# A change to a kernel

A Trainium2 kernel in Tile for eight cores. Each change is traced through the code before it is run; then its result is given, and at the end why.

## The inputs

From the reference program:

~~~python
D_MODEL = 1024
BATCH = 1
SEQ = 1024
DEPTH = 1
GRID_W = 64
CTX_LEN = 256
D_A = D_MODEL
SGU_GROUPS = 8
SGU_GROUP_DIM = D_A // SGU_GROUPS
SGU_CHUNK = 128
D_B = D_MODEL
HGRN_HEAD_DIM = 128
HGRN_HEADS = D_B // HGRN_HEAD_DIM
HGRN_CHUNK = 64
D_FF = 2816
CONV_W = 3
N_MOD = 6
RMS_EPS = 1e-6
LN_EPS = 1e-5
IN_SPLITS = (D_B, 2 * D_B, 3 * D_B, 4 * D_B, 4 * D_B + D_A, 4 * D_B + 2 * D_A, 5 * D_B + 2 * D_A, 5 * D_B + 2 * D_A + D_MODEL)
D_IN = 5 * D_B + 2 * D_A + 2 * D_MODEL
kernel_name = 'hybrid_sgu_hgrn2_convffn_prefix_dit'
_first_inputs = setup_float32
_narrow_inputs = setup_float32
~~~

The reference program's inputs, by name, type and shape, before any split over the cores:

~~~text
x: bfloat16 [1, 1024, 1024]
c: bfloat16 [1, 1024]
ctx: bfloat16 [1, 256, 1024]
c_ctx: bfloat16 [1024]
ada_w: bfloat16 [1, 1024, 6144]
ada_b: bfloat16 [1, 6144]
norm1_w: bfloat16 [1, 1024]
w_in: bfloat16 [1, 1024, 9216]
sgu_ln_w: bfloat16 [1, 1024]
sgu_ln_b: bfloat16 [1, 1024]
sgu_w: bfloat16 [1, 8, 128, 128]
sgu_b: bfloat16 [1, 8, 128]
hgrn_lower_bounds: bfloat16 [1, 2048]
hgrn_norm_w: bfloat16 [1, 128]
w_branch_a: bfloat16 [1, 1024, 1024]
w_branch_b: bfloat16 [1, 1024, 1024]
w_out: bfloat16 [1, 1024, 1024]
norm2_w: bfloat16 [1, 1024]
ffn_w_up: bfloat16 [1, 1024, 5632]
ffn_conv_w: bfloat16 [1, 3, 3, 2816]
ffn_conv_b: bfloat16 [1, 2816]
ffn_w_down: bfloat16 [1, 2816, 1024]
final_norm_w: bfloat16 [1024]
~~~

## The kernel

This version passes the check below. Parts that the changes do not touch are left out, as marked.

~~~python
import concourse.bass as bass
import concourse.tile as tile
from concourse import mybir
BF = mybir.dt.bfloat16
F32 = mybir.dt.float32
U16 = mybir.dt.uint16
ALU = mybir.AluOpType
ACT = mybir.ActivationFunctionType
AX = mybir.AxisListType
ALL8 = ("core_a", "core_b", "hbm")
GROUPS = [list(range(8))]
D = 1024
# ... lines 13 to 33 left out
class Kern:
# ... lines 35 to 48 left out
    def rsqrt(self, out, in_, scale, eps, n, tag):
        nc = self.nc
        nc.vector.tensor_scalar(out, in_, scale, eps, op0=ALU.mult, op1=ALU.add)
        nc.gpsimd.tensor_tensor(out, out, self.mhalf[:, 0:n], op=ALU.pow)
    def run(self):
# ... lines 54 to 61 left out
        ident = p0.tile([128, 128], BF, name="ident")
        pair = p0.tile([128, 128], F32, name="pair")
        self.mhalf = p0.tile([128, 16], F32, name="mhalf")
        s_g = p0.tile([128, 8, 2, 128], BF, name="s_g")
# ... lines 66 to 71 left out
        vT = p0.tile([128, 66], F32, name="vT")
# ... lines 73 to 89 left out
        x1 = p0.tile([128, D], BF, name="x1")
        sw = p0.tile([128, 128], BF, name="sw")
        lnb = p0.tile([128, 128], BF, name="lnb")
        bsb = p0.tile([128, 128], BF, name="bsb")
# ... lines 94 to 96 left out
        g.memset(ident[:], 1.0)
        g.affine_select(out=ident[:], in_=ident[:], compare_op=ALU.is_equal, fill=0.0, base=0, pattern=[[-1, 128]], channel_multiplier=1)
        with tc.sbuf_pool(name="p1", bufs=1) as p1:
            self.p1 = p1
            self.hT = p1.tile([128, 8, 1280], BF, name="hT", tag="hT")
            self.win = p1.tile([128, 9, 8, 128], BF, name="win", tag="win")
# ... lines 103 to 106 left out
            for d in "fb":
                self.X[d] = (p1.tile([128, 1024], F32, name="sg" + d, tag="sg" + d), p1.tile([128, 1024], BF, name="k" + d, tag="k" + d))
            with tc.psum_pool(name="ps1", bufs=1) as ps:
                self.ps = ps
                self.prologue()
                with tc.sbuf_pool(name="p1b", bufs=1, reuse_waits="tile") as pb:
                    self.pb = pb
                    self.mixer()
            with tc.sbuf_pool(name="p3", bufs=1, reuse_waits="tile") as p3:
                self.p3 = p3
# ... lines 117 to 120 left out
    def prologue(self):
        tc, nc, ins, ps = self.tc, self.nc, self.ins, self.ps
        sp, ac = nc.sync, nc.scalar
        V, S, G, T = nc.vector, nc.scalar, nc.gpsimd, nc.tensor
        with tc.sbuf_pool(name="p1a", bufs=1) as pa:
# ... lines 126 to 133 left out
            def ldw(part):
                sp.dma_start(out=self.win[:, part, :, :], in_=wv[:, :, bass.ds(pid * 128 + part * 1024, 128)])
# ... lines 136 to 152 left out
            wm = ps.tile([128, 128], F32, name="wm", tag="tp", bufs=2)
            for _ in range(6):
                T.matmul(wm[:], self.ident[:], self.ident[:], start=True, stop=True)
            mp = ps.tile([128, 16, 2], F32, name="mp", tag="mm", bufs=4)
            for j in range(16):
                T.matmul(mp[:, j, :], ada[:, j * 128 : j * 128 + 128], sc[:], start=True, stop=True)
            for _ in range(30):
                T.matmul(wm[:], self.ident[:], self.ident[:], start=True, stop=True)
            V.tensor_copy(self.modp1[:], mp[:])
            self.allgather(self.modr1[:], self.modp1[:].rearrange("p a b -> p (a b)"), "R p f -> S p R f", "mod1")
# ... lines 163 to 170 left out
            for part in (3, 5, 4, 8, 6, 7):
                ldw(part)
# ... lines 173 to 189 left out
            def trans(o, grp, k):
                for i, t in enumerate(grp):
                    T.transpose(o[:, i * 128 : i * 128 + 128], xt[:, t, k * 128 : k * 128 + 128], self.ident[:])
                return o
            def evac(tp, grp, k, vec, act):
                n = len(grp) * 128
                o = self.hT[:, k, grp[0] * 128 : grp[0] * 128 + n]
                if not act:
                    V.tensor_scalar(o, tp, self.a1[:, k, vec : vec + 1], sh1[:, k, vec : vec + 1], op0=ALU.mult, op1=ALU.add)
                else:
                    S.activation(o, tp, ACT.Identity, bias=sh1[:, k, vec : vec + 1], scale=self.a1[:, k, vec : vec + 1])
# ... lines 201 to 204 left out
            h0, h1, hc = [0, 1, 2, 3], [4, 5, 6, 7], [8, 9]
# ... lines 206 to 208 left out
            sq(2, "a")
            sq(3, "v")
            rs(2)
            norm(0)
            norm(1)
            norm(2)
            norm(3)
            for a in range(4):
                for b in range(4):
                    G.tensor_copy(self.pair[a * 32 : a * 32 + 32, b * 32 : b * 32 + 32], self.ident[a * 32 : a * 32 + 32, a * 32 : a * 32 + 32])
            vp = ps.tile([128, 66], BF, name="vp", tag="tp", bufs=2)
            T.transpose(vp[:], vr[:], self.ident[0:66, 0:66])
            V.tensor_copy(self.vT[:], vp[:])
            o0 = sum([bank("mm", 4) for _ in range(4)], [])
            t0 = [trans(o0[k], h0, k) for k in range(8)]
            V.tensor_reduce(self.mod1[:].rearrange("p a b -> p (a b)"), self.modr1[:].rearrange("p r f -> p f r"), axis=AX.X, op=ALU.add)
            bia = self.vT[:, 16:32].unsqueeze(2).to_broadcast([128, 16, 2])
# ... lines 226 to 233 stand in the diff
            rs(4)
            sq(6, "a")
            sq(7, "v")
# ... lines 237 to 243 stand in the diff
            self.q0 = self.projT(0, 0)
            sq(8, "a")
            sq(9, "v")
            rs(8)
# ... lines 248 to 274 stand in the diff
        sp, V, T = nc.sync, nc.vector, nc.tensor
        mq = ps.tile([128, 32, 2], F32, name="mq", tag="tp", bufs=2)
        for j in range(32):
            T.matmul(mq[:, j, :], self.ada1[:, j * 128 : j * 128 + 128], self.sc[:], start=True, stop=True)
        V.tensor_copy(self.modp2[:], mq[:])
        self.allgather(self.modr2[:], self.modp2[:].rearrange("p a b -> p (a b)"), "R p f -> S p R f", "mod2")
        sp.dma_start(out=self.scr2[:], in_=self.modp2[0:1, 0, :])
        pid = self.pid
        sp.dma_start(out=self.sw[:], in_=ins["sgu_w"][0, 0])
        sp.dma_start(out=self.lnb[:], in_=ins["sgu_ln_b"][0].partition_broadcast(128))
        sp.dma_start(out=self.bsb[:], in_=ins["sgu_b"][0, 0].partition_broadcast(128))
        for h in range(2):
            sp.dma_start(out=self.xown[h * 64 : h * 64 + 64, :], in_=ins["x"][0, bass.ds(pid * 64 + h * 512, 64), :])
        for c in range(4):
            sp.dma_start(out=self.fw[c * 32 : c * 32 + 32, :], in_=ins["final_norm_w"][c * 256 : c * 256 + 256].partition_broadcast(32))
        for w, name in ((self.wa, "w_branch_a"), (self.wb, "w_branch_b")):
            wvv = ins[name][0].rearrange("(k p) c -> p k c", p=128)
            for q in range(4):
                sp.dma_start(out=w[:, 2 * q : 2 * q + 2, :], in_=wvv[:, 2 * q : 2 * q + 2, :])
    def early(self, d, h):
        S = self.nc.scalar
        p = getattr(self, d + str(h))
# ... lines 297 to 307 stand in the diff
        hT, win = self.hT, self.win
        V, S, G, T = nc.vector, nc.scalar, nc.gpsimd, nc.tensor
        mrst = pb.tile([128, 8, 128], BF, name="mrst")
        G.memset(mrst[:], 1.0)
        G.memset(mrst[:, :, 0:1], 0.0)
        XG, CG = {}, {}
        for d in "fb":
            XG[d] = pb.tile([128, 1025], F32, name="g" + d, tag="g" + d)
            G.memset(XG[d][:, 0:1], 0.0)
            CG[d] = pb.tile([128, 257], F32, name="cg" + d)
            G.memset(CG[d][:, (256 if d == "f" else 0) :][:, 0:1], 1.0)
        o128 = pb.tile([128, 128], BF, name="o128")
        G.memset(o128[:], 1.0 / 128.0)
        QA = {}
        for d in "fb":
            QA[d] = pb.tile([128, 8, 4, 128], BF, name="Q" + d)
            for j in range(4):
# ... lines 325 to 327 left out
        mf = pb.tile([128, 128], BF, name="mf")
        mb = pb.tile([128, 128], BF, name="mb")
        for name, m, sgn in (("f", mf, 1), ("b", mb, -1)):
# ... lines 331 to 333 left out
        for d in "fb":
            A[d] = pb.tile([128, 8, 128], BF, name="A" + d)
            G.memset(A[d][:], 0.0)
        zer = pb.tile([128, 512], BF, name="zer")
        G.memset(zer[:], 0.0)
        X, CK = self.X, {}
        for d in "fb":
            CK[d] = pb.tile([128, 256], BF, name="ck" + d)
        for d in "fb":
            S.activation(XG[d][:, 1:], X[d][0][:], ACT.Ln)
        sq1 = pb.tile([128, 512], BF, name="sq1", tag="sq", bufs=2)
        S.activation(sq1[:], self.q1[:], ACT.Sigmoid)
        for d, part in (("f", 1), ("b", 2)):
            p = ps.tile([128, 256], F32, name="pc", tag="mm", bufs=4)
            for k in range(8):
                T.matmul(p[:], win[:, part, k, :], hT[:, k, 1024:1280], start=(k == 0), stop=(k == 7))
# ... lines 350 to 356 stand in the diff
        def scan(d):
            b = p1.tile([128, 8, 4, 32], F32, name="b" + d, tag="b" + d)
            bf_ = b[:].rearrange("p n j t -> p (n j t)")
            if d == "f":
                V.tensor_tensor_scan(bf_, mr, XG[d][:, 1:1025], 0.0, op0=ALU.mult, op1=ALU.add)
            else:
                V.tensor_tensor_scan(bf_, XG[d][:, 0:1024], mr, 0.0, op0=ALU.add, op1=ALU.mult)
            Bx[d] = b
        def refs(d):
            g, b = XG[d], Bx[d]
            fwd = d == "f"
            rc = 15 if fwd else 16
            ref = pb.tile([128, 8, 4], F32, name="ref" + d)
            tmp = pb.tile([128, 8, 18], F32, name="tmp" + d)
            exs = pb.tile([128, 8, 18], F32, name="exs" + d)
            exb = pb.tile([128, 8, 16], BF, name="exb" + d)
# ... lines 373 to 378 left out
            else:
                gl = g[:, 1:1025].rearrange("p (n t) -> p n t", n=8)[:, :, 127:128]
                V.tensor_copy(tmp[:, :, 0:4], ref[:])
                V.tensor_tensor(tmp[:, :, 4:5], b[:, :, 3, 31:32], gl, op=ALU.add)
                V.tensor_tensor(tmp[:, :, 5:6], tmp[:, :, 4:5], ref[:, :, 3:4], op=ALU.subtract)
            vers = []
            off = 6
            for j in ((0, 1, 2) if fwd else (1, 2, 3)):
                blk = (j + 1, 4) if fwd else (0, j)
                n_ = blk[1] - blk[0]
                rj = ref[:, :, j : j + 1].to_broadcast([128, 8, n_])
                ri = ref[:, :, blk[0] : blk[1]]
                if fwd:
                    V.tensor_tensor(tmp[:, :, off : off + n_], ri, rj, op=ALU.subtract)
                else:
                    V.tensor_tensor(tmp[:, :, off : off + n_], rj, ri, op=ALU.subtract)
                vers.append((j, blk, off))
                off += n_
            (V if fwd else G).tensor_tensor(b[:], b[:], ref[:].unsqueeze(3).to_broadcast([128, 8, 4, 32]), op=ALU.subtract)
# ... lines 398 to 417 stand in the diff
            for k in range(8):
                T.matmul(p[:], hT[:, k, t * 128 : t * 128 + 128], win[:, 3, k, :], start=(k == 0), stop=(k == 7))
            S.copy(ivt[:, t, 0, :], p[:])
        def pvi(t):
            p = ps.tile([128, 2, 128], F32, name="pvi", tag="mm", bufs=4)
            for k in range(8):
                T.matmul(p[:], hT[:, k, t * 128 : t * 128 + 128], win[:, 3:6:2, k, :], start=(k == 0), stop=(k == 7))
            return p
        def exps(d):
            b, r = Bx[d], R[d]
            bf_ = b[:].rearrange("p n j t -> p (n j t)")
            sgn = 1.0 if d == "f" else -1.0
            S.activation(r["exs"][:, :, 0:12], r["tmp"][:, :, 0:12], ACT.Exp)
            r["eQ"] = p1.tile([128, 1024], BF, name="eQ" + d, tag="sg" + d)
            r["K1"] = pb.tile([128, 1024], BF, name="K1" + d)
            r["K2"] = pb.tile([128, 2, 1024], BF, name="K2" + d, tag="g" + d)
            S.activation(r["K1"][:], bf_, ACT.Exp, scale=-sgn)
            S.activation(r["eQ"][:], bf_, ACT.Exp, scale=sgn)
        def keys(d):
            r = R[d]
# ... lines 438 to 441 left out
        def queries(d):
            r = R[d]
            Q = QA[d]
            dg = Q[:].rearrange("p n j (i t) -> p n (j i) t", i=4)[:, :, 0:16:5, :]
            V.tensor_tensor(dg, r["eQ"][:].rearrange("p (n j t) -> p n j t", n=8, j=4), q[:].rearrange("p (n j t) -> p n j t", n=8, j=4), op=ALU.mult)
            for j, blk, off in r["vers"]:
                n_ = blk[1] - blk[0]
                V.tensor_tensor(
                    Q[:, :, j, blk[0] * 32 : blk[1] * 32].rearrange("p n (i t) -> p n i t", t=32),
                    Q[:].rearrange("p n j (i t) -> p n (j i) t", i=4)[:, :, blk[0] * 5 : (blk[1] - 1) * 5 + 1 : 5, :],
                    r["exb"][:, :, off : off + n_].unsqueeze(3).to_broadcast([128, 8, n_, 32]),
                    op=ALU.mult,
                )
            r["Q"] = Q
        exps("f")
        pv = [pvi(t) for t in range(4)]
        keys("f")
# ... lines 459 to 469 stand in the diff
        def pog2(h, p, sq):
            V.scalar_tensor_tensor(sog[:, h * 512 : h * 512 + 512], sq[:], 1.0, p[:], op0=ALU.add, op1=ALU.mult)
        def pgate(gi, h):
            p = self.projT(7 + gi, h)
            S.activation(self.s_g[:, :, gi, h * 64 : h * 64 + 64], p[:].rearrange("p (j t) -> p j t", j=8), ACT.Tanh, scale=0.5)
        def k2t(d):
            tp = ps.tile([128, 1024], BF, name="k2tp", tag="tp", bufs=2)
            for n in range(8):
                T.transpose(tp[:, n * 128 : n * 128 + 128], R[d]["K2"][:, 0, n * 128 : n * 128 + 128], self.ident[:])
            S.copy(R[d]["K2"][:, 1, :], tp[:])
# ... lines 480 to 492 stand in the diff
        sog = pb.tile([128, 1024], BF, name="sog")
        KT, S0 = {}, {}
        def cstate(d):
            tp = ps.tile([128, 256], BF, name="ctp", tag="tp", bufs=2)
            for j in range(2):
                T.transpose(tp[:, j * 128 : j * 128 + 128], CE[d][:, j * 128 : j * 128 + 128], self.ident[:])
            KT[d] = pb.tile([128, 256], BF, name="ckt" + d)
            S.copy(KT[d][:], tp[:])
        def cstate2(d):
# ... lines 502 to 508 stand in the diff
            for t in rng:
                for k in range(8):
# ... lines 511 to 550 stand in the diff
            wu = p1.tile([128, 8, FS], BF, name="wup%d" % w, tag="b" + "fb"[w])
            nc.sync.dma_start(out=wu[:], in_=wuv[:, :, bass.ds(self.pid * FS + w * DFF, FS)])
            self.wup.append(wu)
        ORD = {"f": list(range(8)), "b": list(range(7, -1, -1))}
        Sst = dict(S0)
        KV = {}
        def kv(d, j, tag, bufs):
            KV[d, j] = ps.tile([128, 4, 128], F32, name="kvp", tag=tag, bufs=bufs)
            for jj in range(j, min(j + 4, 7)):
                m_ = ORD[d][jj]
                T.matmul(KV[d, j][:, jj % 4, :], R[d]["kt"][:, m_ * 128 : m_ * 128 + 128], ivt[:, m_, 0, :], start=True, stop=True)
        op = ps.tile([128, 8, 128], F32, name="op", tag="oo", bufs=1)
        def step(d, j):
            r, n = R[d], ORD[d][j]
            sbf = pb.tile([128, 128], BF, name="sbf" + d, tag="sbf" + d, bufs=8)
            if d == "f":
                G.tensor_scalar(sbf[:], Sst[d][:], r["exs"][:, n, 5:6], None, op0=ALU.mult)
            else:
# ... lines 569 to 575 stand in the diff
        orr = pb.tile([128, 8], F32, name="orr")
        on = p1.tile([128, 8, 128], BF, name="on", tag="sgb")
        mu = pb.tile([128, 8], F32, name="mu")
        var = pb.tile([128, 8], F32, name="var")
        rs = pb.tile([128, 8], F32, name="rs")
        vn = p1.tile([128, 8, 128], BF, name="vn", tag="kf")
        osq = p1.tile([128, 8, 128], BF, name="osq", tag="sgf")
        def hsl(a, h):
            if h == 0:
                return a[:, 2:6].unsqueeze(1)
            return a[:].rearrange("p (x y) t -> p x y t", y=2)[:, 0:4:3]
        def hsm(a, h):
            return a[:, 2:6].unsqueeze(1) if h == 0 else a[:].rearrange("p (x y) -> p x y", y=2)[:, 0:4:3]
        def osquare(h):
            S.activation(hsl(osq, h), hsl(op, h), ACT.Square)
        def osum(h):
            V.tensor_reduce(hsm(os_, h), hsl(osq, h), axis=AX.X, op=ALU.add)
            V.tensor_scalar(hsm(orr, h), hsm(os_, h), 1.0 / 128.0, 1e-6, op0=ALU.mult, op1=ALU.add)
            G.tensor_tensor(hsm(orr, h), hsm(orr, h), hsm(self.mhalf[:, 0:8], h), op=ALU.pow)
        def onorm(h):
            sc_ = hsm(orr, h).unsqueeze(3)
            V.tensor_tensor(hsl(on, h), hsl(op, h), sc_.to_broadcast(list(hsl(on, h).shape)), op=ALU.mult)
        def vnorm(rng):
            for t in rng:
                V.tensor_scalar(vn[:, t, :], gv[:, t, :], mu[:, t : t + 1], rs[:, t : t + 1], op0=ALU.subtract, op1=ALU.mult)
        NS = ((2, 3, 4, 5), (0, 1, 6, 7))
        def oT(h):
            tp = ps.tile([128, 512], BF, name="otp", tag="tp", bufs=2)
            for i, n in enumerate(NS[h]):
                T.transpose(tp[:, i * 128 : i * 128 + 128], on[:, n, :], self.ident[:])
            return tp
        def yb(h, tp):
            for i in range(2):
                n = NS[h][2 * i]
                hh, j0 = n // 4, n % 4 * 2
                V.scalar_tensor_tensor(
                    self.s_b[:, j0 : j0 + 4, hh * 64 : hh * 64 + 64],
                    tp[:, i * 256 : i * 256 + 256].rearrange("p (j t) -> p j t", j=4),
                    self.vT[:, 65:66],
                    sog[:, n * 128 : n * 128 + 256].rearrange("p (j t) -> p j t", j=4),
                    op0=ALU.mult,
                    op1=ALU.mult,
                )
        def mix(gq):
            mx = ps.tile([128, 4, 128], F32, name="mx", tag="mm", bufs=4)
            for i in range(4):
                T.matmul(mx[:, i, :], vn[:, gq * 4 + i, :], swT[:], start=True, stop=True)
            return mx
        def yaf(gq, mx):
            ya = pb.tile([128, 4, 128], BF, name="ya", tag="sq", bufs=2)
            V.scalar_tensor_tensor(ya[:], mx[:], self.vT[:, 64:65], addT[:].unsqueeze(1).to_broadcast([128, 4, 128]), op0=ALU.mult, op1=ALU.add)
            V.tensor_tensor(self.s_a[:, :, gq * 64 : gq * 64 + 64], ya[:].rearrange("p n t -> p (n t)").rearrange("p (j t) -> p j t", j=8), gu[:, gq * 512 : gq * 512 + 512].rearrange("p (j t) -> p j t", j=8), op=ALU.mult)
        for hh in range(2):
            T.matmul(op[:, hh * 4 : hh * 4 + 4, :].rearrange("p n t -> p (n t)"), self.ident[:], zer[:], start=True, stop=False, skip_group_check=True)
        def local(d):
            for n in range(8):
# ... lines 632 to 676 stand in the diff
        V.scalar_tensor_tensor(self.a2[:], self.mod2[:, 16:24, 0], 1.0, self.vT[:, 8:16], op0=ALU.add, op1=ALU.mult)
# ... lines 678 to 688 stand in the diff
        V.scalar_tensor_tensor(var[:], sts[:, :, 1], 1.0 / D, var[:], op0=ALU.mult, op1=ALU.subtract)
# ... lines 690 to 696 stand in the diff
        mx1 = mix(1)
        yaf(0, mx0)
        yaf(1, mx1)
        self.alltoall(self.r_a[:], self.s_a[:], "R p S f -> S p R f", "a2a_a")
        gp2 = ps.tile([128, 2, 128], F32, name="gp2", tag="mm", bufs=4)
        for i in range(2):
            for c in range(4):
                T.matmul(gp2[c * 32 : c * 32 + 32, i, :], self.gbf[:, 1, c * 2 + i : c * 2 + i + 1].to_broadcast([128, 32]), self.ident[:], start=True, stop=True, tile_position=(0, c * 32))
        S.copy(self.g2r[:], gp2[:].rearrange("p a b -> p (a b)"))
    def merge(self):
        tc, nc, ins, ps, p3, p1 = self.tc, self.nc, self.ins, self.ps, self.p3, self.p1
        V, S, G, T = nc.vector, nc.scalar, nc.gpsimd, nc.tensor
        pid = self.pid
        wup = self.wup
        wdA = p1.tile([128, 5, 2, D], BF, name="wdA", tag="hT")
        wdW = p1.tile([128, 4, 2, D], BF, name="wdW", tag="win")
        wdC = self.wa[:].rearrange("p (i u) c -> p i u c", u=2)
        cw = p3.tile([10, FS], BF, name="cw")
# ... lines 715 to 728 left out
        self.apad = apad = p3.tile([128, 3, 18, 66], BF, name="apad")
# ... lines 730 to 732 left out
        for h in range(2):
            sg = p3.tile([128, 8, 3, 64], BF, name="sg%d" % h)
            G.memset(sg[96:128, :, 2, :], 0.0)
            self.sg.append(sg)
        cwT = p3.tile([128, 3, 10], F32, name="cwT")
        V.memset(cwT[:], 0.0)
        ubs = p3.tile([128, 6], F32, name="ubs")
        V.memset(ubs[:], 0.0)
        self.PT = (0, 1, 2, 3)
        diag = p3.tile([128, 3, len(self.PT), 128], BF, name="diag")
        self.diag, self.cwT, self.ubs = diag, cwT, ubs
        mT = p1.tile([128, 8, 128], BF, name="mT", tag="kb")
        ta = p3.tile([128, 8, 128], BF, name="ta")
        tb = p3.tile([128, 8, 128], BF, name="tb")
        def branch(gi, hh):
            w, r, dst = ((self.wa, self.r_a, ta), (self.wb, self.r_b, tb))[gi]
            zp = ps.tile([128, 4, 128], F32, name="zp", tag="mm", bufs=4)
            for i in range(4):
                m = hh * 4 + i
                for k in range(8):
                    mm = T.matmul(zp[:, i, :], w[:, k, m * 128 : m * 128 + 128], r[:, k, :], start=(k == 0), stop=(k == 7))
                    if gi == 1 and hh == 0 and i == 0 and k == 0:
                        load_down(range(9), mm)
            s = slice(hh * 4, hh * 4 + 4)
            V.scalar_tensor_tensor(dst[:, s, :], self.r_g[:, s, gi, :], 1.0, zp[:], op0=ALU.add, op1=ALU.mult)
        def msum(hh):
            s = slice(hh * 4, hh * 4 + 4)
            V.tensor_tensor(mT[:, s, :], ta[:, s, :], tb[:, s, :], op=ALU.add)
        xp = [ps.tile([128, 512], F32, name="xp%d" % c, tag="dp", bufs=2) for c in range(2)]
        for c in range(2):
            T.matmul(xp[c][:], self.ident[:], self.xown[:, c * 512 : c * 512 + 512], start=True, stop=False)
# ... lines 764 to 770 left out
        cp = ps.tile([128, 3, 10], BF, name="cp", tag="tp", bufs=1)
        for t, (o, n) in enumerate(FT):
            T.transpose(cp[0:n, t, :], cw[:, o : o + n], self.ident[0:10, 0:10])
# ... lines 774 to 776 left out
        for w in range(2):
            for t, (o, n) in enumerate(FT):
# ... lines 779 to 793 left out
        for t in range(3):
            for i, j in enumerate(self.PT):
                G.tensor_scalar(diag[:, t, i, :], self.ident[:], cwT[:, t, j : j + 1], None, op0=ALU.mult)
# ... lines 797 to 800 left out
        ss = p3.tile([128, 2], F32, name="ss2")
        jk = p3.tile([128, 512], BF, name="jk2")
        for c in range(2):
            S.activation(jk[:], xp[c][:], ACT.Square, accum_out=ss[:, c : c + 1])
        r2 = p3.tile([128, 1], F32, name="r2")
        V.tensor_tensor(r2[:], ss[:, 0:1], ss[:, 1:2], op=ALU.add)
# ... lines 807 to 809 left out
        S.activation(h2[:, 512:1024], xp[1][:], ACT.Copy, scale=r2[:])
        tps = []
        for kh in range(2):
            tp = ps.tile([128, 4, 128], BF, name="h2tp", tag=("tp", "cv")[kh], bufs=1)
            for k in range(4):
                T.transpose(tp[:, k, :], h2[:, (kh * 4 + k) * 128 : (kh * 4 + k) * 128 + 128], self.ident[:])
            tps.append(tp)
        self.hr = []
        for h in range(2):
            rh = p3.tile([128, 2, 8, 256], BF, name="rh%d" % h, tag="rh%d" % h)
            for kh in range(2):
                sh = p3.tile([128, 4, 64], BF, name="sh%d%d" % (h, kh))
                (V.tensor_copy if h == 0 else S.copy)(sh[:], tps[kh][:, :, h * 64 : h * 64 + 64])
                self.allgather(rh[:, kh], sh[:].rearrange("p k t -> p (k t)"), "R p f -> S p R f", "ag_h%d%d" % (h, kh))
            self.hr.append(rh)
        for k in range(4, 8):
            for w in range(2):
                V.tensor_scalar(wup[w][:, k, :], wup[w][:, k, :], self.a2[:, k : k + 1], None, op0=ALU.mult)
# ... lines 828 to 833 stand in the diff
        apad = self.apad
        def up(w, t, h):
            o, n = FT[t]
            p = ps.tile([128, 512], F32, name="up", tag="mm", bufs=4)
            rh = self.hr[h][:].rearrange("p a r (k t) -> p a k r t", k=4)
            for k in range(8):
                mm = T.matmul(p[0:n, :], self.wup[w][:, k, o : o + n], rh[:, k // 4, k % 4, :, :], start=(k == 0), stop=(k == 7))
                if k == 7 and w == 0 and t == 0 and h == 1:
                    self.load_rest(mm)
            return p
        def fa(t, h):
            o, n = FT[t]
            p = up(0, t, h)
            S.activation(apad[0:n, t, 1 + h * 8 : 9 + h * 8, 1:65], p[0:n, :].rearrange("p (r c) -> p r c", c=64), ACT.Identity, bias=self.ubs[0:n, t : t + 1])
        def tap(t, h, j):
            n = FT[t][1]
            dy, dx = j // 3, j % 3
            return apad[0:n, t, h * 8 + dy : h * 8 + dy + 8, dx : dx + 64]
        def fconv(t, h):
            n = FT[t][1]
            cp = ps.tile([128, 8, 64], F32, name="cvp", tag="cv", bufs=1)
            for i, j in enumerate(self.PT):
                T.matmul(cp[0:n], self.diag[0:n, t, i, 0:n], tap(t, h, j), start=(i == 0), stop=(i == len(self.PT) - 1))
            acc = p3.tile([128, 8, 64], F32, name="acc", tag="acc", bufs=2)
            src = cp
            for j in range(9):
                if j not in self.PT:
                    V.scalar_tensor_tensor(acc[0:n], tap(t, h, j), self.cwT[0:n, t, j : j + 1], src[0:n], op0=ALU.mult, op1=ALU.add)
                    src = acc
            return acc
        def fv(t, h, acc):
            n = FT[t][1]
            ge = p3.tile([128, 512], BF, name="ge", tag="ge", bufs=2)
            S.activation(ge[0:n, :], acc[0:n].rearrange("p r c -> p (r c)"), ACT.Gelu_apprx_tanh, bias=self.cwT[0:n, t, 9:10])
            vp = up(1, t, h)
            V.scalar_tensor_tensor(self.sg[h][0:n, :, t, :], vp[0:n, :].rearrange("p (j t) -> p j t", t=64), self.ubs[0:n, 3 + t : 4 + t], ge[0:n, :].rearrange("p (j t) -> p j t", t=64), op0=ALU.add, op1=ALU.mult)
# ... lines 870 to 882 stand in the diff
                for t, (o, n) in enumerate(FT):
                    for c in range(4):
                        T.matmul(dp[c * 32 : c * 32 + 32, :], rg[h][0:n, r, t * 64 + o32 : t * 64 + o32 + 32], self.wdn[r, t][:, c * 256 : c * 256 + 256], start=(r == 0 and t == 0), stop=(r == 7 and t == 2), tile_position=(0, c * 32))
        F = [dict() for _ in range(4)]
        def fin1(q, dp):
            y = p3.tile([128, 256], F32, name="y%d" % q)
# ... lines 889 to 895 stand in the diff
            pp = ps.tile([128, 1], F32, name="pp", tag="tp", bufs=1)
            T.matmul(pp[:], self.pair[:], F[q]["fs"][:], start=True, stop=True)
            fr = p3.tile([128, 1], F32, name="fr%d" % q)
            self.rsqrt(fr[:], pp[:], 1.0 / D, 1e-6, 1, "r4")
            so = p3.tile([128, 256], BF, name="so%d" % q)
            V.scalar_tensor_tensor(so[:], F[q]["y"][:], fr[:], self.fw[:], op0=ALU.mult, op1=ALU.mult)
            if q % 2 == 0:
                self.ro = p3.tile([128, 2, 8, 256], BF, name="ro%d" % (q // 2), tag="rh%d" % (q // 2))
            ro = self.ro[:, q % 2]
            self.allgather(ro, so[:], "R p f -> S p R f", "ag_o%d" % q)
            ov = self.outs[0][0, q // 2 * 512 : q // 2 * 512 + 512, :].rearrange("(j a t) (c f) -> a c t j f", j=8, a=2, c=4)[q % 2]
            for c in range(4):
                eng = nc.sync if c % 2 == 0 else nc.scalar
                eng.dma_start(out=ov[c], in_=ro[c * 32 : c * 32 + 32, :, :])
        fa(0, 0)
        fa(1, 0)
        fa(0, 1)
        a00 = fconv(0, 0)
        fa(1, 1)
        a10 = fconv(1, 0)
        fa(2, 0)
        fa(2, 1)
        a20 = fconv(2, 0)
        fv(0, 0, a00)
        a01 = fconv(0, 1)
        fv(1, 0, a10)
        fv(2, 0, a20)
        xchg(0)
        a11 = fconv(1, 1)
        fv(0, 1, a01)
        a21 = fconv(2, 1)
# ... lines 927 to 933 stand in the diff
            fin1(q - 1, dp[q - 1])
            down(q, range(6), dp[q])
            fin2(q - 1)
            down(q, range(6, 8), dp[q])
        fin1(3, dp[3])
        fin2(3)
~~~

## The check

Each version is built for the chip and then run in the instruction-level simulator with its race detector on. The run must end, and the outputs must be finite and agree with the reference within bounds. A version can fail by a data race, a semaphore race, a deadlock, NaN or inf, wrong values, a read of memory that it has not written, or a refusal by the build. The simulator fills memory that was never written with NaN and refuses most reads of bytes that still belong to an earlier tile. Tile gives a tile its slot at its first write; tiles of one tag take their slots in the order in which the code first writes them, while other ready work may be reordered; a deadlock over slots is found when the kernel is built. The race detector takes semaphore waits and drains, with what follows from them, as order. Queue order serves between TensorE's matmuls and transposes, except in the row-tile case below; on another engine it does not order a compute instruction's write after an earlier compute instruction's read, whatever the distance. It also counts as data races, when nothing orders them, two engines on one PSUM bank and 32-partition quadrant, reads included; two matmuls from different row tiles of one tiling mode into one bank and quadrant; and two Pool instructions in which different Q7 cores both read or both write the same 16 partitions, the cores being counted from each operand's start partition. A wait on an engine's compute instruction covers its earlier compute instructions. Most reads of SBUF or PSUM bytes last written under another tensor's name are refused, padding included.

## Change 1, to the kernel above

~~~diff
--- before.py
+++ after.py
@@ -226,8 +226,8 @@
             V.tensor_tensor(self.mod1[:], self.mod1[:], bia, op=ALU.add)
             nw = self.vT[:, 0:8].unsqueeze(2).to_broadcast([128, 8, 2])
             V.scalar_tensor_tensor(self.a1[:], self.mod1[:, 8:16, :], 1.0, nw, op0=ALU.add, op1=ALU.mult)
-            AK = (1, 4, 6)
-            for k in range(8):
+            AK = (2, 3, 6)
+            for k in (0, 2, 1, 3, 4, 6, 5, 7):
                 evac(t0[k], h0, k, 0, k in AK)
             sq(4, "a")
             sq(5, "v")
@@ -237,7 +237,7 @@
             rs(6)
             for t in range(4, 8):
                 norm(t)
-            self.f0 = self.projT(1, 0)
+            self.f0 = self.projT(1, 0, order=(0, 2, 1, 4, 3, 5, 6, 7))
             self.early("f", 0)
             self.b0 = self.projT(2, 0)
             self.early("b", 0)
@@ -248,27 +248,25 @@
             ow = ps.tile([128, 4, 512], BF, name="tpw", tag="oo", bufs=1)
             o1 = bank("tp", 2) + bank("tp", 2) + [ow[:, k, :] for k in range(4)]
             t1 = [trans(o1[k], h1, k) for k in range(8)]
-            BK = (1, 3, 6)
-            for k in range(4):
+            BK = (2, 3, 6, 7)
+            for k in (0, 2, 1, 3, 4, 6, 5, 7):
                 evac(t1[k], h1, k, 0, k in BK)
             norm(8)
             norm(9)
-            for k in range(4, 8):
-                evac(t1[k], h1, k, 0, k in BK)
+            self.f1 = self.projT(1, 1, order=(0, 1, 2, 4, 5, 3, 6, 7))
             sq0 = pa.tile([128, 512], BF, name="sq0")
             S.activation(sq0[:], self.q0[:], ACT.Sigmoid)
+            V.tensor_tensor(self.q[:, 0:512], sq0[:], self.q0[:], op=ALU.mult)
+            self.early("f", 1)
+            V.tensor_scalar(self.vT[:, 65:66], self.vT[:, 65:66], 0.5, None, op0=ALU.mult)
+            self.b1 = self.projT(2, 1)
+            self.early("b", 1)
             o2 = bank("tp", 2) + bank("tp", 2)
             o2 = [o2[k // 2][:, k % 2 * 256 : k % 2 * 256 + 256] for k in range(8)]
             for k in range(8):
                 trans(o2[k], hc, k)
-            self.f1 = self.projT(1, 1)
             for k in range(8):
                 evac(o2[k], hc, k, 1, False)
-            self.early("f", 1)
-            V.tensor_tensor(self.q[:, 0:512], sq0[:], self.q0[:], op=ALU.mult)
-            V.tensor_scalar(self.vT[:, 65:66], self.vT[:, 65:66], 0.5, None, op0=ALU.mult)
-            self.b1 = self.projT(2, 1)
-            self.early("b", 1)
             self.q1 = self.projT(0, 1)
     def mods2(self):
         nc, ins, ps = self.nc, self.ins, self.ps
@@ -297,11 +295,11 @@
         sg, kk = self.X[d]
         S.activation(sg[:, h * 512 : h * 512 + 512], p[:], ACT.Sigmoid)
         S.activation(kk[:, h * 512 : h * 512 + 512], p[:], ACT.Sigmoid, scale=-1.0)
-    def projT(self, part, half, tag="mm"):
+    def projT(self, part, half, order=range(8)):
         nc, ps = self.nc, self.ps
         p = ps.tile([128, 512], F32, name="pj", tag="mm", bufs=4)
-        for k in range(8):
-            nc.tensor.matmul(p[:], self.win[:, part, k, :], self.hT[:, k, half * 512 : half * 512 + 512], start=(k == 0), stop=(k == 7))
+        for k in order:
+            nc.tensor.matmul(p[:], self.win[:, part, k, :], self.hT[:, k, half * 512 : half * 512 + 512], start=(k == order[0]), stop=(k == order[7]))
         return p
     def mixer(self):
         tc, nc, ins, ps, pb, p1 = self.tc, self.nc, self.ins, self.ps, self.pb, self.p1
@@ -350,7 +348,6 @@
             o = 0 if d == "f" else 1
             S.activation(CG[d][:, o : o + 256], p[:], ACT.Sigmoid)
             S.activation(CK[d][:], p[:], ACT.Sigmoid, scale=-1.0)
-        self.mods2()
         Bx = {}
         mr = mrst[:].rearrange("p n t -> p (n t)")
         R = {}
@@ -398,20 +395,19 @@
             R[d] = dict(tmp=tmp, exs=exs, exb=exb, vers=vers, jv=0 if fwd else 3)
         scan("f")
         refs("f")
+        self.mods2()
+        q = self.q
+        V.tensor_tensor(q[:, 512:1024], sq1[:], self.q1[:], op=ALU.mult)
         scan("b")
         refs("b")
         CE = {}
-        for d in "fb":
-            e = pb.tile([128, 256], BF, name="ce" + d)
+        def cdecay(d):
+            e = CE[d] = pb.tile([128, 256], BF, name="ce" + d)
             if d == "f":
                 V.tensor_tensor_scan(e[:, ::-1], CG[d][:, 256:0:-1], zer[:, 0:256], 1.0, op0=ALU.mult, op1=ALU.add)
             else:
                 V.tensor_tensor_scan(e[:], CG[d][:, 0:256], zer[:, 0:256], 1.0, op0=ALU.mult, op1=ALU.add)
-            CE[d] = e
-        q = self.q
-        V.tensor_tensor(q[:, 512:1024], sq1[:], self.q1[:], op=ALU.mult)
-        for d in "fb":
-            V.tensor_tensor(CE[d][:], CE[d][:], CK[d][:], op=ALU.mult)
+            V.tensor_tensor(e[:], e[:], CK[d][:], op=ALU.mult)
         ivt = p1.tile([128, 10, 2, 128], BF, name="ivt")
         for t in (8, 9):
             p = ps.tile([128, 128], F32, name="pci", tag="tp", bufs=2)
@@ -459,11 +455,12 @@
         for t in range(2):
             S.copy(ivt[:, t, :, :], pv[t][:])
         queries("f")
+        cdecay("f")
+        cdecay("b")
         exps("b")
         for t in range(2, 4):
             S.copy(ivt[:, t, :, :], pv[t][:])
-        def pog(h):
-            p = self.projT(6, h)
+        def pog(p):
             sq = pb.tile([128, 512], BF, name="sq", tag="sq", bufs=2)
             S.activation(sq[:], p[:], ACT.Tanh, scale=0.5)
             return p, sq
@@ -480,13 +477,17 @@
             R[d]["kt"] = R[d]["K2"][:, 1, :]
         def scores(d):
             r = R[d]
-            mu = (mf if d == "f" else mb)[:].bitcast(U16)
+            r["sa"] = []
             for gq in range(2):
                 sa = ps.tile([128, 4, 128], F32, name="sap", tag="mm", bufs=4)
                 for i in range(4):
                     n = gq * 4 + i
                     for j in range(4):
                         T.matmul(sa[j * 32 : j * 32 + 32, i, :], r["K1"][:, n * 128 + j * 32 : n * 128 + j * 32 + 32], r["Q"][:, n, j, :], start=True, stop=True, tile_position=(0, j * 32))
+                r["sa"].append(sa)
+        def masked(d):
+            mu = (mf if d == "f" else mb)[:].bitcast(U16)
+            for gq, sa in enumerate(R[d]["sa"]):
                 V.copy_predicated(A[d][:, gq * 4 : gq * 4 + 4, :], mu.unsqueeze(1).to_broadcast([128, 4, 128]), sa[:])
         gv = p1.tile([128, 8, 128], BF, name="gv")
         gu = pb.tile([128, 1024], BF, name="gu")
@@ -502,7 +503,7 @@
             sp0 = ps.tile([128, 128], F32, name="sp0", tag="tp", bufs=2)
             for j in range(2):
                 T.matmul(sp0[:], KT[d][:, j * 128 : j * 128 + 128], ivt[:, 8 + j, 0, :], start=(j == 0), stop=(j == 1))
-            S0[d] = pb.tile([128, 128], F32, name="S" + d, tag="S" + d, bufs=3)
+            S0[d] = pb.tile([128, 128], F32, name="S" + d, tag="S" + d, bufs=4)
             S.copy(S0[d][:], sp0[:])
         pv4 = ps.tile([128, 4, 2, 128], F32, name="pv4", tag="oo", bufs=1)
         def pvb(rng):
@@ -511,40 +512,33 @@
                     T.matmul(pv4[:, t - 4, :, :], hT[:, k, t * 128 : t * 128 + 128], win[:, 3:6:2, k, :], start=(k == 0), stop=(k == 7), skip_group_check=True)
         pvb((4,))
         scores("f")
-        pvb((5, 6))
         keys("b")
+        masked("f")
+        pvb((5, 6, 7))
         queries("b")
         cstate("f")
         cstate("b")
-        pvb((7,))
-        cstate2("f")
-        cstate2("b")
-        for i in range(2):
-            S.copy(ivt[:, 4 + 2 * i : 6 + 2 * i, :, :], pv4[:, 2 * i : 2 * i + 2, :, :])
-        scores("b")
-        u0 = self.projT(4, 0)
-        S.activation(gu[:, 0:512], u0[:], ACT.Gelu_apprx_tanh)
-        k2t("f")
-        k2t("b")
-        u1 = self.projT(4, 1)
         sw, lnb, bsb = self.sw, self.lnb, self.bsb
         tp = ps.tile([128, 128], BF, name="swp", tag="tp", bufs=2)
         T.transpose(tp[:], sw[:], self.ident[:])
         swT = pb.tile([128, 128], BF, name="swT")
         S.copy(swT[:], tp[:])
-        S.activation(gu[:, 512:1024], u1[:], ACT.Gelu_apprx_tanh)
+        for i in range(2):
+            S.copy(ivt[:, 4 + 2 * i : 6 + 2 * i, :, :], pv4[:, 2 * i : 2 * i + 2, :, :])
+        k2t("f")
+        scores("b")
+        masked("b")
+        cstate2("f")
+        cstate2("b")
+        u0 = self.projT(4, 0)
+        k2t("b")
+        S.activation(gu[:, 0:512], u0[:], ACT.Gelu_apprx_tanh)
         def vstat(t):
             S.activation(gv[:, t, :], ivt[:, t, 1, :], ACT.Gelu_apprx_tanh, accum_out=self.st[:, t, 0:1])
             junk = pb.tile([128, 128], BF, name="vjunk", tag="vjunk", bufs=1)
             S.activation(junk[:], gv[:, t, :], ACT.Square, accum_out=self.st[:, t, 1:2])
         def vgather():
             self.allgather(self.strv[:], self.st[:].rearrange("p a b -> p (a b)"), "R p f -> S p R f", "stats")
-        adp = ps.tile([128, 128], F32, name="adp", tag="mm", bufs=4)
-        T.matmul(adp[:], lnb[:], swT[:], start=True, stop=False)
-        T.matmul(adp[:], o128[:], bsb[:], start=False, stop=True)
-        addT = pb.tile([128, 128], F32, name="addT")
-        S.copy(addT[:], adp[:])
-        gates = [(1, 1), (0, 0), (0, 1)]
         self.wup = []
         wuv = ins["ffn_w_up"][0].rearrange("(k p) c -> p k c", p=128)
         for w in range(2):
@@ -569,7 +563,7 @@
                 S.activation(sbf[:], Sst[d][:], ACT.Copy, scale=r["exs"][:, n, 5:6])
             T.matmul(op[:, n, :], r["Q"][:, n, r["jv"], :], sbf[:], start=False, stop=False, skip_group_check=True)
             if j < 7:
-                Sn = pb.tile([128, 128], F32, name="S" + d, tag="S" + d, bufs=3)
+                Sn = pb.tile([128, 128], F32, name="S" + d, tag="S" + d, bufs=4)
                 V.scalar_tensor_tensor(Sn[:], Sst[d][:], r["exs"][:, n, 4:5], KV[d, j // 4 * 4][:, j % 4, :], op0=ALU.mult, op1=ALU.add)
                 Sst[d] = Sn
         os_ = pb.tile([128, 8], F32, name="os_")
@@ -632,45 +626,19 @@
                 T.matmul(op[:, n, :], A[d][:, n, :], ivt[:, n, 0, :], start=False, stop=False, skip_group_check=True)
         local("f")
         kv("f", 0, "mm", 4)
+        kv("f", 4, "tp", 2)
         kv("b", 0, "mm", 4)
-        kv("f", 4, "tp", 2)
         kv("b", 4, "tp", 2)
         local("b")
         def steps(*js):
             for j in js:
                 for d in "fb":
                     step(d, j)
-        steps(0, 1)
-        og0 = pog(0)
-        vstat(0)
-        vstat(1)
-        steps(2, 3)
-        og1 = pog(1)
-        vstat(2)
-        vstat(3)
-        steps(4, 5)
-        sts = pb.tile([128, 8, 2], F32, name="sts")
-        steps(6)
-        osquare(0)
-        osum(0)
-        steps(7)
-        osquare(1)
-        for t in range(4, 8):
-            vstat(t)
-        vgather()
-        g00 = self.projT(8, 0)
-        S.activation(self.s_g[:, :, 1, 0:64], g00[:].rearrange("p (j t) -> p j t", j=8), ACT.Tanh, scale=0.5)
-        pgate(*gates[0])
-        osum(1)
-        onorm(0)
-        tp0 = oT(0)
-        pog2(0, *og0)
-        pog2(1, *og1)
-        onorm(1)
-        tp1 = oT(1)
-        pgate(*gates[1])
-        yb(0, tp0)
-        yb(1, tp1)
+        u1 = self.projT(4, 1)
+        steps(0, 1, 2, 3, 4)
+        S.activation(gu[:, 512:1024], u1[:], ACT.Gelu_apprx_tanh)
+        p_og0 = self.projT(6, 0)
+        steps(5, 6)
         V.tensor_reduce(self.mod2[:].rearrange("p a b -> p (a b)"), self.modr2[:].rearrange("p r f -> p f r"), axis=AX.X, op=ALU.add)
         m2 = self.mod2[:, :, 0]
         V.tensor_tensor(m2, m2, self.vT[:, 32:64], op=ALU.add)
@@ -678,11 +646,39 @@
         V.tensor_copy(self.sh2b[:], self.mod2[:, 8:16, 0])
         V.tensor_scalar(self.gbf[:, 0, :], self.mod2[:, 0:8, 0], 0.5, None, op0=ALU.mult)
         V.tensor_copy(self.gbf[:, 1, :], self.mod2[:, 24:32, 0])
+        osquare(0)
+        osum(0)
+        steps(7)
+        osquare(1)
+        p_og1 = self.projT(6, 1)
+        for t in range(8):
+            vstat(t)
+        vgather()
+        og0 = pog(p_og0)
+        og1 = pog(p_og1)
+        osum(1)
+        onorm(0)
+        pog2(0, *og0)
+        pog2(1, *og1)
+        tp0 = oT(0)
+        pgate(1, 0)
+        onorm(1)
+        yb(0, tp0)
+        tp1 = oT(1)
+        pgate(1, 1)
+        yb(1, tp1)
         for hh in range(2):
             gp = ps.tile([128, 4, 128], F32, name="gp", tag="tp", bufs=2)
             for i in range(4):
                 T.matmul(gp[:, i, :], self.gbf[:, 0, hh * 4 + i : hh * 4 + i + 1].to_broadcast([128, 128]), self.ident[:], start=True, stop=True)
             S.copy(self.grow[:, hh * 512 : hh * 512 + 512], gp[:].rearrange("p a b -> p (a b)"))
+        adp = ps.tile([128, 128], F32, name="adp", tag="mm", bufs=4)
+        T.matmul(adp[:], lnb[:], swT[:], start=True, stop=False)
+        T.matmul(adp[:], o128[:], bsb[:], start=False, stop=True)
+        addT = pb.tile([128, 128], F32, name="addT")
+        S.copy(addT[:], adp[:])
+        pgate(0, 0)
+        sts = pb.tile([128, 8, 2], F32, name="sts")
         V.tensor_reduce(sts[:].rearrange("p a b -> p (a b)"), self.strv[:].rearrange("p r f -> p f r"), axis=AX.X, op=ALU.add)
         V.tensor_scalar(mu[:], sts[:, :, 0], 1.0 / D, None, op0=ALU.mult)
         V.tensor_tensor(var[:], mu[:], mu[:], op=ALU.mult)
@@ -690,7 +686,7 @@
         V.tensor_scalar(var[:], var[:], 0.0, 1e-5, op0=ALU.max, op1=ALU.add)
         G.tensor_tensor(rs[:], var[:], self.mhalf[:, 0:8], op=ALU.pow)
         self.alltoall(self.r_b[:], self.s_b[:], "R p S f -> S p R f", "a2a_b")
-        pgate(*gates[2])
+        pgate(0, 1)
         self.alltoall(self.r_g[:].rearrange("p r g t -> p r (g t)"), self.s_g[:].rearrange("p r g t -> p r (g t)"), "R p S f -> S p R f", "a2a_g")
         vnorm(range(8))
         mx0 = mix(0)
@@ -828,6 +824,10 @@
         x1 = self.x1
         for c in range(2):
             S.copy(x1[:, c * 512 : c * 512 + 512], xp[c][:])
+        self.x1c = p3.tile([128, 4, 256], BF, name="x1c")
+        for q in range(4):
+            for c in range(4):
+                nc.sync.dma_start(out=self.x1c[c * 32 : c * 32 + 32, q, :], in_=x1[q * 32 : q * 32 + 32, c * 256 : c * 256 + 256])
     def ffn(self):
         tc, nc, ins, ps, p3 = self.tc, self.nc, self.ins, self.ps, self.p3
         V, S, G, T = nc.vector, nc.scalar, nc.gpsimd, nc.tensor
@@ -870,13 +870,6 @@
         rg = [self.p1.tile([128, 8, 192], BF, name="rg%d" % h, tag="sg" + "fb"[h]) for h in range(2)]
         def xchg(h):
             self.alltoall(rg[h][:], self.sg[h][:].rearrange("p s a t -> p s (a t)"), "R p S f -> S p R f", "a2a_d%d" % h)
-        def resid(q):
-            fp = ps.tile([128, 256], F32, name="fp", tag="mm", bufs=4)
-            for c in range(4):
-                T.matmul(fp[c * 32 : c * 32 + 32, :], self.ident[:, q * 32 : q * 32 + 32], self.x1[:, c * 256 : c * 256 + 256], start=True, stop=True, tile_position=(0, c * 32))
-            xc = p3.tile([128, 256], F32, name="x1c%d" % q)
-            S.copy(xc[:], fp[:])
-            return xc
         def down(q, rs, dp):
             h, o32 = q // 2, q % 2 * 32
             for r in rs:
@@ -889,7 +882,7 @@
             jk = p3.tile([128, 256], BF, name="jky")
             fs = p3.tile([128, 1], F32, name="fs%d" % q)
             V.tensor_tensor(y[:], dp[:], self.g2r[:], op=ALU.mult)
-            V.tensor_tensor(y[:], y[:], x1c[q][:], op=ALU.add)
+            V.tensor_tensor(y[:], y[:], self.x1c[:, q, :], op=ALU.add)
             V.scalar_tensor_tensor(jk[:], y[:], 1.0, y[:], op0=ALU.mult, op1=ALU.mult, accum_out=fs[:])
             F[q].update(y=y, fs=fs)
         def fin2(q):
@@ -927,7 +920,6 @@
         fv(1, 1, a11)
         fv(2, 1, a21)
         xchg(1)
-        x1c = [resid(q) for q in range(4)]
         dp = [ps.tile([128, 256], F32, name="dp", tag="dp", bufs=2) for _ in range(4)]
         down(0, range(8), dp[0])
         for q in range(1, 4):
~~~

### Trace

1. Hunks in order.
- Prologue: `AK` becomes (2, 3, 6), and the `evac` order over `t0` changes (mm banks to hT columns 0:512). `f0` gets a k order.
- `BK` and the `t1` evac order change. `f1`, `b1` and both `early` calls move ahead of the context transposes (tags mm and tp).
- `projT` loses `tag` and gains `order`.
- `mods2()` moves behind `refs("f")`, and the second q product moves with it.
- `cdecay` replaces the CE loops and is called after `queries("f")`.
- `pog` takes a ready PSUM tile, and `scores` splits into `scores` and `masked`.
- Tags Sf and Sb go from 3 slots to 4 in `pb`.
- Mixer middle: pvb, cstate, swT, k2t, u0, u1 and adp are reordered, and `gates` is removed.
- Tail: steps, vstat, gates, mod2 and oT are reordered.
- Merge: a new `x1c` tile is filled by 16 DMAs. `resid` is removed and `fin1` reads `self.x1c`.

2. Accumulation in `projT`. Does a permuted k break the start flag? With (0,2,1,4,3,5,6,7), start fires at k=0 and stop at k=7. (0,1,2,4,5,3,6,7) also runs 0 to 7, and `range(8)[0]`, `range(8)[7]` give 0 and 7. Each order holds every k once, so the sum is the same up to fp32 rounding. Printed callers pass no `tag`.

3. Evacuation banks. `o0` takes four mm banks, each yielding two bf16 [128,512] tiles, so k=6 on ScalarE and k=7 on VectorE share a bank. Is that a collision? The halves belong to one PSUM tile, and Tile serialises two engines on one bank within a tensor. In `t1`, k=4,5 fill the first bank of `ow` (4 × 1 KiB = 2 banks) and 6,7 the second. With BK=(2,3,6,7), each bank has one reader engine. Both loops visit all eight k, so hT 0:1024 is complete before `f1` reads half 1.

4. Prologue slots. After mp, the mm order is o0 ×4, f0, b0, q0, f1, b1, q1. f1 takes the fourth slot, b1 needs f0's (released by `early("f", 0)`), and q1 needs b0's. These releases are ScalarE reads written earlier than the waiting matmul. The o2 tp banks wait for evac of `t1` k=0..3, also earlier. `self.q[:, 0:512]` reads `sq0` and q0 after both are written. `early("f", 1)` uses `getattr(self, "f1")`, now set before it. The context columns 1024:1280 are evacuated before the `pc` matmuls in the mixer.

5. Moved `mods2`. Who needs its products before its new place? `sw`, `lnb`, `bsb` are first read in swT and adp, far below. `modr2` is read only in the tail's `V.tensor_reduce`. mq takes tp after o2 and before pci, and its `V.tensor_copy` releases it. `q[:, 512:1024]` is written before `queries("f")` reads q, and releases q1 and sq1 before pvi needs mm slots.

6. `cdecay`. It reads `CG`, `CK` and `zer`, all written by then, and writes CE before `cstate` transposes it. f and b have distinct names "cef" and "ceb". The second instruction rewrites e in place after the scan; VectorE needs a semaphore there by the Trainium skill's VectorE page on DRAIN, and Tile supplies one for a tracked dependency.

7. mm slots in the mixer. Writers in order: pc ×2, pvi ×4, sap f ×2, sap b ×2, u0, kv f0, kv b0, u1, p_og0, p_og1, then four pgates with adp between, mx0, mx1, gp2. Could the tag wedge?
- sap f needs pvi 0 and 1 copied, and `S.copy(ivt[:, t...` stands before `scores`.
- sap b takes pvi 2 and 3's slots, copied as well.
- u0 takes sap f0 and kv f0 takes sap f1, both freed by `masked("f")`. kv b0 and u1 take the sap b slots, freed by `masked("b")`.
- Live now: u0, kv f0, kv b0, u1. p_og0 needs u0's slot, and its Gelu is written well before.
- p_og1 needs kv f0's, whose last read is step j=3, done inside `steps(0, 1, 2, 3, 4)`.
- pgate(1,0) needs kv b0's, also free; the next takes u1's, freed by the Gelu after step 4. adp follows, on p_og0's slot, freed by `pog2(0, *og0)`.
No waiting matmul depends on a later matmul.

8. tp slots (2): pci ×2, ctp f, ctp b, swp, k2tp f, sp0 f, sp0 b, k2tp b, kv f4, kv b4, otp 0, otp 1, gp ×2. Each of the first nine is emptied by an `S.copy` written beside it. kv f4 and b4 hold both slots through steps 4 to 6, and no tp tile is written until `oT(0)` after step 7. gp hh=0 needs otp 0 freed by `yb(0, tp0)`, earlier in the code. `kt` exists for both d before any `kv`.

9. `oo`. pv4 is filled by `pvb((4,))` then `pvb((5, 6, 7))`. t outer and k inner means each group closes before the next `start=True` in its bank, which clears bits and not data. The ivt copies read all four, and the `op` zero matmul follows them.

10. Step loop. For j=0, Sst is S0; Sn takes new slots of tag Sf, with 4 now. For j=7 no Sn is made. Growth in pb is 2 × 512 B per partition; the total cannot be formed from the printed lines. More slots only relax ordering.

11. Statistics and gates. vstat runs t=0..7 before `vgather`, and `sts` is made before its first write. Gates (1,0), (1,1), (0,0), (0,1) fill all of `s_g` before its alltoall. Tag sq (2): sq1, og0, og1, ya, ya; ya 0 needs `pog2(0)`, written earlier. `addT` is defined before `yaf` runs, and `onorm(h)` precedes `oT(h)` in each case. `osum(0)` writes only chunks 2..5, the ones step 7 (chunks 7 and 0) does not touch; `osquare(0)` and T on the shared `op` banks are serialised by Tile.

12. `x1c`. Does the DMA map as `resid` did? Old: fp[c*32+i] = x1[q*32+i, c*256:...]. New: `x1c[c*32 : c*32+32, q, :]` from `x1[q*32 : q*32+32, c*256...]`, the same element. For q=3, c=3: rows 96:128, columns 768:1024 to partitions 96:128. Both are SBUF, bf16, 2-D, partition in dim 0. All 128 × 4 × 256 elements are covered by 16 pieces. x1 is written by two `S.copy` just above. The tile costs 2 KiB against four removed 1 KiB fp32 tiles, so p3 shrinks. `fin1` adds an fp32 and a bf16 SBUF input, both starting at partition 0, which is legal. x1 was already bf16, so values agree.

13. The sync queue. Could the 16 DMAs block something x1 needs? They stand last in `merge`; the sync work printed after them is later than x1's copies. Removing `resid` frees mm slots, and dp[0], dp[1] wait on xp, whose last printed read is the x1 copy.

14. Weighing. No unordered access, slot cycle or unwritten read follows from the printed lines. The riskiest new access is `fin1` reading `self.x1c[:, q, :]`, closed by the 16-DMA loop covering every partition and q. The remaining doubt is the 1 KiB in pb and the left-out lines. The forecast is a pass.

Verdict before the run: it passes the check (chance of passing: 86 in 100).

### Result

The version passed the check.

## Why change 1 passed

A near version read memory that it had not written, or went out of bounds:

~~~text
concourse.bass_interp.WorkerFailure: Worker process crashed during simulation: 2 (exit code 1)
Worker 2 raised RuntimeError: Attempt to read data for sbuf tensor sog_736 (id: 104) accessed memory that's uninitialized
~~~

From that version to this one:

~~~diff
--- before.py
+++ after.py
@@ -660,9 +660,9 @@
         onorm(0)
         pog2(0, *og0)
+        pog2(1, *og1)
         tp0 = oT(0)
         pgate(1, 0)
         onorm(1)
         yb(0, tp0)
-        pog2(1, *og1)
         tp1 = oT(1)
         pgate(1, 1)
~~~

The tightest order is in the tail, around `sog`. `pog2(h, ...)` writes `sog[:, h * 512 : h * 512 + 512]`, but `yb(h, tp)` does not read the same half. With `NS = ((2, 3, 4, 5), (0, 1, 6, 7))`, `yb(0, tp0)` takes n = 2 and n = 4, so it reads columns 256:512 and 512:768. `yb(1, tp1)` takes n = 0 and n = 6, columns 0:256 and 768:1024. Each `yb` call therefore needs both `pog2` calls written first.

This version writes `pog2(0, *og0)` and `pog2(1, *og1)` before `tp0 = oT(0)` and `yb(0, tp0)`. The near version put `pog2(1, *og1)` after `yb(0, tp0)`, so columns 512:768 had no earlier writer, and Tile derives dependencies only from accesses already traced. The message, a read of uninitialized `sog_736`, prints no columns or instruction. The code names the pair: in the printed lines only `yb` reads `sog`, `yb(1, tp1)` stood after both `pog2` calls in either version, and the moved `pog2(1, *og1)` is the only difference between the two.

In the kernel before the change both `pog2` calls also stood ahead of `yb(0, tp0)`. The deciding rule, that unwritten memory may as a rule not be read, comes from the check and the message; the columns come from the code.

On a chip. No chip run of this version is shown, and a pass in the simulator leaves that open.

The trace in hindsight. The forecast was right. The pass rested on steps 7 and 8 (slots) and 12 (the `x1c` mapping), whose conclusions hold on a recount. The place that broke nearby was not examined: step 11 tests `osum`, `onorm`, `oT` and tag sq, but never asks which `sog` columns `yb(0, tp0)` reads, and the riskiest access named was `x1c` instead. Step 14's doubts, the 1 KiB in `pb` and the left-out lines, are settled by the pass for the build and the simulator.

To carry over. When calls that fill and consume one tile by halves are reordered, work out each consumer's columns from its index table, since the same argument `h` may select different columns in the writer and in the reader.
